# Moving the one-hot scratch (iota row and second-key mask) of the PEER gate build to other PSUM banks, and single-buffering the coefficient hand-off from ACT to DVE

A Trainium2 kernel in raw Bass, reviewed for correctness before it was run.

## The reference

~~~python
import math
import jax, jax.numpy as jnp
from jax import lax
import numpy as np
D_MODEL = 1024
BATCH = 1
SEQ = 256
DEPTH = 2
CHUNK = 64
PLE_DIM = 256
NORM_EPS = 1e-6
A_HEADS = 8
A_KV_HEADS = 2
A_GROUP = A_HEADS // A_KV_HEADS
A_HEAD_DIM = 64
A_WINDOW = 128
A_WINDOW_CHUNKS = A_WINDOW // CHUNK
ROPE_THETA = 10000.0
B_HEADS = 4
B_HEAD_DIM = 128
B_WIDTH = B_HEADS * B_HEAD_DIM
B_CONV = 4
C_WIDTH = 512
C_BLOCKS = 8
C_BLOCK_DIM = C_WIDTH // C_BLOCKS
C_CONV = 4
LRU_C = 8.0
PEER_HEADS = 8
PEER_NKEYS = 128
PEER_EXPERTS = PEER_NKEYS * PEER_NKEYS
PEER_QDIM = 256
PEER_HALF = PEER_QDIM // 2
PEER_TOPK = 16
PEER_TOKEN_BLOCK = 128
A_Q_DIM = A_HEADS * A_HEAD_DIM
A_KV_DIM = A_KV_HEADS * A_HEAD_DIM
IN_SIZES = (A_Q_DIM, A_KV_DIM, A_KV_DIM, 3 * B_WIDTH, B_HEADS, B_HEADS, B_WIDTH, C_WIDTH, C_WIDTH, D_MODEL, D_MODEL, D_MODEL)
IN_COLS = sum(IN_SIZES)
kernel_name = 'hybrid_swa_deltanet_rglru_peer_trunk'
def rmsnorm(x, w):
    xf = x.astype(jnp.float32)
    y = xf * lax.rsqrt(jnp.mean(xf * xf, axis=-1, keepdims=True) + NORM_EPS)
    return (y * w.astype(jnp.float32)).astype(x.dtype)
def l2norm(x):
    xf = x.astype(jnp.float32)
    return xf * lax.rsqrt(jnp.sum(xf * xf, axis=-1, keepdims=True) + NORM_EPS)
def causal_depthwise_conv(x, w):
    k, c = w.shape
    return lax.conv_general_dilated(x, w[:, None, :].astype(x.dtype), window_strides=(1,), padding=[(k - 1, 0)], dimension_numbers=('NWC', 'WIO', 'NWC'), feature_group_count=c)
def rope(x, positions):
    half = x.shape[-1] // 2
    inv_freq = ROPE_THETA ** (-jnp.arange(half, dtype=jnp.float32) / half)
    ang = positions.astype(jnp.float32)[..., None] * inv_freq
    cos = jnp.cos(ang)[:, :, None, :]
    sin = jnp.sin(ang)[:, :, None, :]
    xf = x.astype(jnp.float32)
    x1, x2 = xf[..., :half], xf[..., half:]
    return jnp.concatenate([x1 * cos - x2 * sin, x2 * cos + x1 * sin], axis=-1).astype(x.dtype)
def sink_softmax(scores, sink):
    m = jnp.maximum(jnp.max(scores, axis=-1, keepdims=True), sink)
    e = jnp.exp(scores - m)
    return e / (jnp.sum(e, axis=-1, keepdims=True) + jnp.exp(sink - m))
def sliding_window_sink_attention(q, k, v, sinks, positions):
    b, s = q.shape[:2]
    n = s // CHUNK
    q = rope(q, positions)
    k = rope(k, positions)
    qb = q.reshape(b, n, CHUNK, A_KV_HEADS, A_GROUP, A_HEAD_DIM)
    kc = k.reshape(b, n, CHUNK, A_KV_HEADS, A_HEAD_DIM)
    vc = v.reshape(b, n, CHUNK, A_KV_HEADS, A_HEAD_DIM)
    shifts = list(range(A_WINDOW_CHUNKS - 1, -1, -1))
    def shift_chunks(t, j):
        return jnp.pad(t, ((0, 0), (j, 0), (0, 0), (0, 0), (0, 0)))[:, :n]
    kb = jnp.concatenate([shift_chunks(kc, j) for j in shifts], axis=2)
    vb = jnp.concatenate([shift_chunks(vc, j) for j in shifts], axis=2)
    chunk_idx = jnp.arange(n)
    valid = jnp.concatenate([jnp.broadcast_to((chunk_idx >= j)[:, None], (n, CHUNK)) for j in shifts], axis=1)
    scores = jnp.einsum('bnqhgd,bnkhd->bnhgqk', qb, kb).astype(jnp.float32) * (A_HEAD_DIM ** -0.5)
    scores = jnp.where(valid[None, :, None, None, None, :], scores, -jnp.inf)
    sink = sinks.astype(jnp.float32).reshape(A_KV_HEADS, A_GROUP)[None, None, :, :, None, None]
    probs = sink_softmax(scores, sink)
    out = jnp.einsum('bnhgqk,bnkhd->bnqhgd', probs.astype(vb.dtype), vb)
    return out.reshape(b, s, A_HEADS * A_HEAD_DIM)
def gated_delta_rule(q, k, v, g, beta):
    b, s, h, dk = q.shape
    n = s // CHUNK
    f32 = jnp.float32
    def to_chunks(t):
        return t.astype(f32).reshape(b, n, CHUNK, h, -1).transpose(1, 0, 3, 2, 4)
    q = to_chunks(q) * (dk ** -0.5)
    k = to_chunks(k)
    v = to_chunks(v)
    g = g.astype(f32).reshape(b, n, CHUNK, h).transpose(1, 0, 3, 2)
    beta = beta.astype(f32).reshape(b, n, CHUNK, h).transpose(1, 0, 3, 2)
    g = jnp.cumsum(g, axis=-1)
    tril = jnp.tril(jnp.ones((CHUNK, CHUNK), dtype=bool))
    strict = jnp.tril(jnp.ones((CHUNK, CHUNK), dtype=bool), -1)
    decay = jnp.exp(jnp.where(tril, g[..., :, None] - g[..., None, :], -jnp.inf))
    k_beta = k * beta[..., None]
    lower = jnp.where(strict, jnp.einsum('nbhid,nbhjd->nbhij', k_beta, k) * decay, 0.0)
    eye = jnp.eye(CHUNK, dtype=f32)
    t_mat = lax.linalg.triangular_solve(eye + lower, jnp.broadcast_to(eye, lower.shape), left_side=True, lower=True, unit_diagonal=True)
    u = jnp.einsum('nbhij,nbhjd->nbhid', t_mat, v * beta[..., None])
    w = jnp.einsum('nbhij,nbhjd->nbhid', t_mat, k_beta * jnp.exp(g)[..., None])
    qk = jnp.einsum('nbhid,nbhjd->nbhij', q, k) * decay
    def step(state, inp):
        q_c, k_c, u_c, w_c, g_c, qk_c = inp
        v_new = u_c - jnp.einsum('bhck,bhkv->bhcv', w_c, state)
        o = jnp.einsum('bhck,bhkv->bhcv', q_c * jnp.exp(g_c)[..., None], state) + jnp.einsum('bhij,bhjv->bhiv', qk_c, v_new)
        g_last = g_c[..., -1:]
        state = state * jnp.exp(g_last)[..., None] + jnp.einsum('bhck,bhcv->bhkv', k_c * jnp.exp(g_last - g_c)[..., None], v_new)
        return state, o
    state0 = jnp.zeros((b, h, dk, v.shape[-1]), f32)
    _, o = lax.scan(step, state0, (q, k, u, w, g, qk))
    return o.transpose(1, 0, 3, 2, 4).reshape(b, s, h, -1)
def rg_lru(x, w_a, b_a, w_i, b_i, lam):
    b, s, w = x.shape
    f32 = jnp.float32
    xf = x.astype(f32)
    xg = xf.reshape(b, s, C_BLOCKS, C_BLOCK_DIM)
    r = jax.nn.sigmoid(jnp.einsum('bsnc,ncd->bsnd', xg, w_a.astype(f32)).reshape(b, s, w) + b_a.astype(f32))
    i = jax.nn.sigmoid(jnp.einsum('bsnc,ncd->bsnd', xg, w_i.astype(f32)).reshape(b, s, w) + b_i.astype(f32))
    log_a = -LRU_C * r * jax.nn.softplus(-lam.astype(f32))
    a = jnp.exp(log_a)
    u = jnp.sqrt(-jnp.expm1(2.0 * log_a)) * (i * xf)
    def combine(left, right):
        a1, h1 = left
        a2, h2 = right
        return a1 * a2, a2 * h1 + h2
    _, hs = lax.associative_scan(combine, (a, u), axis=1)
    return hs.astype(x.dtype)
def peer_ffn(x, w_q, sub_keys, u_tab, v_tab):
    b, s, d = x.shape
    t = b * s
    xt = x.reshape(t, d)
    q = (xt @ w_q).astype(jnp.float32).reshape(t, PEER_HEADS, 2, PEER_HALF)
    sub_scores = jnp.einsum('thsd,hsnd->thsn', q, sub_keys.astype(jnp.float32))
    top_s, top_i = lax.top_k(sub_scores, PEER_TOPK)
    cand = top_s[:, :, 0, :, None] + top_s[:, :, 1, None, :]
    best_s, best_j = lax.top_k(cand.reshape(t, PEER_HEADS, PEER_TOPK * PEER_TOPK), PEER_TOPK)
    idx1 = jnp.take_along_axis(top_i[:, :, 0], best_j // PEER_TOPK, axis=-1)
    idx2 = jnp.take_along_axis(top_i[:, :, 1], best_j % PEER_TOPK, axis=-1)
    experts = idx1 * PEER_NKEYS + idx2
    gates = jax.nn.softmax(best_s, axis=-1)
    nb = t // PEER_TOKEN_BLOCK
    def expert_block(args):
        xb, eb, gb = args
        act = jax.nn.gelu(jnp.einsum('thkd,td->thk', u_tab[eb], xb).astype(jnp.float32))
        coef = (act * gb).astype(v_tab.dtype)
        return jnp.einsum('thk,thkd->td', coef, v_tab[eb])
    out = lax.map(expert_block, (xt.reshape(nb, PEER_TOKEN_BLOCK, d), experts.reshape(nb, PEER_TOKEN_BLOCK, PEER_HEADS, PEER_TOPK), gates.reshape(nb, PEER_TOKEN_BLOCK, PEER_HEADS, PEER_TOPK)))
    return out.reshape(b, s, d).astype(x.dtype)
def hybrid_layer(h, p_i, positions, norm_mix, w_in, attn_sinks, dn_conv, dn_a_log, dn_dt_bias, dn_norm, lru_conv_w, lru_conv_b, lru_w_a, lru_b_a, lru_w_i, lru_b_i, lru_lambda, w_branch_a, w_branch_b, w_branch_c, w_out, norm_ffn, peer_w_q, peer_sub_keys, peer_u, peer_v, norm_ple, ple_w_gate, ple_w_proj):
    b, s, _ = h.shape
    n = rmsnorm(h, norm_mix)
    z = n @ w_in
    split_points = np.cumsum(IN_SIZES)[:-1].tolist()
    a_q, a_k, a_v, b_qkv, b_beta, b_alpha, b_gate, c_x, c_y, g_a, g_b, g_c = jnp.split(z, split_points, axis=-1)
    y_a = sliding_window_sink_attention(a_q.reshape(b, s, A_HEADS, A_HEAD_DIM), a_k.reshape(b, s, A_KV_HEADS, A_HEAD_DIM), a_v.reshape(b, s, A_KV_HEADS, A_HEAD_DIM), attn_sinks, positions)
    qkv = jax.nn.silu(causal_depthwise_conv(b_qkv, dn_conv))
    bq, bk, bv = jnp.split(qkv, 3, axis=-1)
    bq = l2norm(bq.reshape(b, s, B_HEADS, B_HEAD_DIM))
    bk = l2norm(bk.reshape(b, s, B_HEADS, B_HEAD_DIM))
    bv = bv.reshape(b, s, B_HEADS, B_HEAD_DIM)
    beta = jax.nn.sigmoid(b_beta.astype(jnp.float32))
    g = -jnp.exp(dn_a_log.astype(jnp.float32)) * jax.nn.softplus(b_alpha.astype(jnp.float32) + dn_dt_bias.astype(jnp.float32))
    o_b = gated_delta_rule(bq, bk, bv, g, beta).astype(h.dtype)
    o_b = rmsnorm(o_b, dn_norm) * jax.nn.silu(b_gate.reshape(b, s, B_HEADS, B_HEAD_DIM))
    y_b = o_b.reshape(b, s, B_WIDTH)
    xc = causal_depthwise_conv(c_x, lru_conv_w) + lru_conv_b
    y_c = rg_lru(xc, lru_w_a, lru_b_a, lru_w_i, lru_b_i, lru_lambda) * jax.nn.gelu(c_y)
    mixed = jax.nn.sigmoid(g_a) * (y_a @ w_branch_a) + jax.nn.sigmoid(g_b) * (y_b @ w_branch_b) + jax.nn.sigmoid(g_c) * (y_c @ w_branch_c)
    h = h + mixed @ w_out
    h = h + peer_ffn(rmsnorm(h, norm_ffn), peer_w_q, peer_sub_keys, peer_u, peer_v)
    h = h + jax.nn.sigmoid(rmsnorm(h, norm_ple) @ ple_w_gate) * (p_i @ ple_w_proj)
    return h
def setup_inputs(seed: int = 0) -> dict:
    key = jax.random.key(seed)
    ks = jax.random.split(key, 40)
    f32 = jnp.float32
    def normal(k, shape, scale):
        return jax.random.normal(k, shape, f32) * scale
    def gain(k, shape):
        return 1.0 + 0.02 * jax.random.normal(k, shape, f32)
    offsets = jax.random.randint(ks[2], (BATCH, 1), 0, 4096, dtype=jnp.int32)
    positions = offsets + jnp.arange(SEQ, dtype=jnp.int32)[None, :]
    lru_u = jax.random.uniform(ks[16], (DEPTH, C_WIDTH), f32, 0.9, 0.999)
    lru_s = lru_u ** (1.0 / LRU_C)
    dt = jnp.exp(jax.random.uniform(ks[8], (DEPTH, B_HEADS), f32, math.log(1e-3), math.log(0.1)))
    return {
        'x': normal(ks[0], (BATCH, SEQ, D_MODEL), 1.0),
        'p': normal(ks[1], (DEPTH, BATCH, SEQ, PLE_DIM), 1.0),
        'positions': positions,
        'norm_mix': gain(ks[3], (DEPTH, D_MODEL)),
        'w_in': normal(ks[4], (DEPTH, D_MODEL, IN_COLS), D_MODEL ** -0.5),
        'attn_sinks': normal(ks[5], (DEPTH, A_HEADS), 0.5),
        'dn_conv': normal(ks[6], (DEPTH, B_CONV, 3 * B_WIDTH), B_CONV ** -0.5),
        'dn_a_log': jnp.log(jax.random.uniform(ks[7], (DEPTH, B_HEADS), f32, 1.0, 16.0)),
        'dn_dt_bias': dt + jnp.log(-jnp.expm1(-dt)),
        'dn_norm': gain(ks[9], (DEPTH, B_HEAD_DIM)),
        'lru_conv_w': normal(ks[10], (DEPTH, C_CONV, C_WIDTH), C_CONV ** -0.5),
        'lru_conv_b': normal(ks[11], (DEPTH, C_WIDTH), 0.01),
        'lru_w_a': normal(ks[12], (DEPTH, C_BLOCKS, C_BLOCK_DIM, C_BLOCK_DIM), C_BLOCK_DIM ** -0.5),
        'lru_b_a': normal(ks[13], (DEPTH, C_WIDTH), 0.01),
        'lru_w_i': normal(ks[14], (DEPTH, C_BLOCKS, C_BLOCK_DIM, C_BLOCK_DIM), C_BLOCK_DIM ** -0.5),
        'lru_b_i': normal(ks[15], (DEPTH, C_WIDTH), 0.01),
        'lru_lambda': jnp.log(lru_s) - jnp.log1p(-lru_s),
        'w_branch_a': normal(ks[17], (DEPTH, A_Q_DIM, D_MODEL), A_Q_DIM ** -0.5),
        'w_branch_b': normal(ks[18], (DEPTH, B_WIDTH, D_MODEL), B_WIDTH ** -0.5),
        'w_branch_c': normal(ks[19], (DEPTH, C_WIDTH, D_MODEL), C_WIDTH ** -0.5),
        'w_out': normal(ks[20], (DEPTH, D_MODEL, D_MODEL), D_MODEL ** -0.5),
        'norm_ffn': gain(ks[21], (DEPTH, D_MODEL)),
        'peer_w_q': normal(ks[22], (DEPTH, D_MODEL, PEER_HEADS * PEER_QDIM), D_MODEL ** -0.5),
        'peer_sub_keys': normal(ks[23], (DEPTH, PEER_HEADS, 2, PEER_NKEYS, PEER_HALF), PEER_HALF ** -0.5),
        'peer_u': normal(ks[24], (DEPTH, PEER_EXPERTS, D_MODEL), D_MODEL ** -0.5),
        'peer_v': normal(ks[25], (DEPTH, PEER_EXPERTS, D_MODEL), PEER_HEADS ** -0.5),
        'norm_ple': gain(ks[26], (DEPTH, D_MODEL)),
        'ple_w_gate': normal(ks[27], (DEPTH, D_MODEL, D_MODEL), D_MODEL ** -0.5),
        'ple_w_proj': normal(ks[28], (DEPTH, PLE_DIM, D_MODEL), PLE_DIM ** -0.5),
        'norm_final': gain(ks[29], (D_MODEL,)),
    }
def reference(x, p, positions, norm_mix, w_in, attn_sinks, dn_conv, dn_a_log, dn_dt_bias, dn_norm, lru_conv_w, lru_conv_b, lru_w_a, lru_b_a, lru_w_i, lru_b_i, lru_lambda, w_branch_a, w_branch_b, w_branch_c, w_out, norm_ffn, peer_w_q, peer_sub_keys, peer_u, peer_v, norm_ple, ple_w_gate, ple_w_proj, norm_final):
    h = x
    for i in range(DEPTH):
        h = hybrid_layer(h, p[i], positions, norm_mix[i], w_in[i], attn_sinks[i], dn_conv[i], dn_a_log[i], dn_dt_bias[i], dn_norm[i], lru_conv_w[i], lru_conv_b[i], lru_w_a[i], lru_b_a[i], lru_w_i[i], lru_b_i[i], lru_lambda[i], w_branch_a[i], w_branch_b[i], w_branch_c[i], w_out[i], norm_ffn[i], peer_w_q[i], peer_sub_keys[i], peer_u[i], peer_v[i], norm_ple[i], ple_w_gate[i], ple_w_proj[i])
    return rmsnorm(h, norm_final)
_drawn_inputs = setup_inputs
def setup_inputs(seed=0):
    import zlib
    import numpy as np
    out = dict(_drawn_inputs(seed))
    spreads = {}
    factors = {'attn_sinks': 7.524,
     'lru_b_a': 26.841,
     'lru_b_i': 20.209,
     'norm_ple': 17.572,
     'norm_final': 8.545}
    for name, (base, spread) in spreads.items():
        noise = np.random.default_rng([zlib.crc32(name.encode()), seed]).standard_normal(out[name].shape)
        drawn = base * np.exp(spread * noise) if base else spread * noise
        out[name] = __import__('jax').numpy.asarray(drawn.astype(out[name].dtype))
    for name, factor in factors.items():
        out[name] = (out[name] * factor).astype(out[name].dtype)
    return out
~~~

## The kernel before

This version failed with a data race:

~~~text
PsumBankConflict: PSUM bank conflict (core 0): PE WRITE(bank6) and the earlier DVE READ(bank6) both use PSUM bank 6, partitions 0-31, and nothing orders them: the earlier instruction is DVE instruction #571 and engine PE is only synchronized with DVE instructions through #569. Two engines may not access one 2048-byte PSUM bank within the same 32-partition quadrant at the same time, reads included and whether or not their bytes overlap (here partitions 0-127 on DVE and 0-127 on PE): the bank is one single-ported RAM per partition and the hardware does not arbitrate. On trn2 the NEFF runs to completion and NRT reports TRAINIUM_NC_ERROR_TYPE_PSUM_COLLISION (NRT_EXEC_COMPLETED_WITH_ERR, code 1004), a colliding read can return corrupted data and a colliding Activation or DVE write is mostly dropped; measured for every pairing of a PE write, an Activation read or write and a DVE read or write in one block, clean across quadrants and across banks. Order the two with a semaphore wait, or put them on different banks. (neuron-cc's scheduler fences such pairs, in a pass concourse does not run; Tile serializes the accesses to each PSUM bank.)
Prior Instruction I-7383 : DVE TensorTensor out=[dt.bfloat16@hot1_1_57_set:[[512, 128], [1, 512]]] in=[dt.float32@route_set+4:[[768, 128], [1, 4], [0, 128]], dt.float32@bank6_set+256:[[512, 128], [0, 4], [1, 128]]] op=AluOpType.is_equal 
[cut]
~~~

Parts that the change does not touch are left out, as marked.

~~~python
from contextlib import ExitStack
import numpy as np
import concourse.bass as bass
from concourse import mybir
D_MODEL, SEQ, DEPTH, CHUNK = 1024, 256, 2, 64
A_HEADS, A_KV, A_DH = 8, 2, 64
B_HEADS, B_DH, C_WIDTH = 4, 128, 512
PLE_DIM = 256
HEADS, NKEYS, TOPK = 8, 128, 16
EPS = 1e-6
ROPE_THETA = 10000.0
LRU_C = 8.0
P = 128
KT = D_MODEL // P
MT_ = SEQ // P
RING = 4
HIGHS = 2
STREAM = ([f"bqkv{i}" for i in range(6)] + ["aq0", "aq1", "akv", "cx0", "cx1", "bg0", "lru", "bg1"]
          + ["cy0", "cy1"] + [f"ga{i}" for i in range(4)] + [f"gb{i}" for i in range(4)]
          + [f"gc{i}" for i in range(4)]
          + ["wa0", "wa1", "wc0", "wc1", "wb0", "wb1"] + [f"wo{i}" for i in range(4)]
          + [f"wq{i}" for i in range(8)] + ["keys"]
          + [f"u{i}" for i in range(64)] + [f"v{i}" for i in range(64)]
          + ["pp"] + [f"pg{i}" for i in range(4)])
NPAIR = len(STREAM)
AHEAD = 3
assert NPAIR % RING == 0 and NPAIR % HIGHS == 0 and DEPTH == 2
AT = {name: n for n, name in enumerate(STREAM)}
UNIT = {"bqkv": 0, "aq": 12, "ak": 16, "av": 17, "cx": 18, "bg": 22, "cy": 26, "ga": 30, "gb": 38, "gc": 46}
NUNIT = 54
PROJ = [name for name in STREAM[:AT["wa0"]] if name != "lru"]
USE = {name: n + (4 if AT[name] > AT["lru"] else 0) for n, name in enumerate(PROJ)}
# ... lines 33 to 36 left out
WHOLE = [AT[name] for name in ("lru", "keys", "pp")]
# ... lines 38 to 43 left out
CONST = {}
# ... lines 45 to 48 left out
NCONST = _at
MIXC = {}
# ... lines 51 to 55 left out
NMIXC = _at
SMALL = {}
# ... lines 58 to 63 left out
NSMALL = _at
def build_trunk(nc, stream, small_dram, p_dram, x_in, pos_in, const_in, mixc_dram, out):
    f32, f32r, i32, u32 = mybir.dt.float32, mybir.dt.float32r, mybir.dt.int32, mybir.dt.uint32
    bf16 = mybir.dt.bfloat16
    ALU = mybir.AluOpType
    ACT = mybir.ActivationFunctionType
    AX = mybir.AxisListType.X
    ADD, SUB, MUL, MAX = ALU.add, ALU.subtract, ALU.mult, ALU.max
    ctx = ExitStack()
    with ctx:
        start_of = {}
        def sb(name, shape, dt=f32):
            start_of[name] = (nc.sbuf_base + 31) // 32 * 32
            return ctx.enter_context(nc.sbuf_tensor(name, shape, dt))
# ... lines 78 to 99 left out
        bank = [ctx.enter_context(nc.psum_tensor(f"bank{i}", [P, 512], f32)) for i in range(8)]
        def c(name):
            a, b = CONST[name] if name in CONST else MIXC[name]
            return (const if name in CONST else mixc)[:, a:b]
        def s(name):
            a, b = SMALL[name]
            return small[:, a:b]
        def area(at, *shape):
# ... lines 108 to 113 left out
            return v
        def two(b):
            return bank[b][:, :].rearrange("p (u t) -> p u t", u=2)
        def four(b):
# ... lines 118 to 120 left out
        CV = NUNIT * SEQ
# ... lines 122 to 159 left out
        qt = area(Q0, 16, SEQ)
        sub = area(Q0 + 4096, 2, 2048)
        sub2 = area(Q0 + 8192, 2048)
        cand = area(Q0 + 12288, 2048)
        cand2 = area(Q0 + 14336, 2048)
        tops = area(Q0, 2, 256)
        topi = big[:, Q0 + 512:Q0 + 1024].bitcast(u32).rearrange("p (m k) -> p m k", m=2)
        best = area(Q0 + 1536, 2, P)
        besti = big[:, Q0 + 1792:Q0 + 2048].bitcast(u32).rearrange("p (m k) -> p m k", m=2)
        half = big[:, Q0 + 2048:Q0 + 2304].bitcast(u32).rearrange("p (m k) -> p m k", m=2)
        halff = area(Q0 + 2304, 2, P)
        picks = picks_[:, :, :].rearrange("p (m k) c -> p m k c", m=2)
        gsum = area(Q0 + 3328, 2, HEADS)
        mx = tiny[:, 0:16].rearrange("p (m a) -> p m a", m=2)
        nmx = tiny[:, 16:32].rearrange("p (m a) -> p m a", m=2)
        den = tiny[:, 32:48].rearrange("p (m a) -> p m a", m=2)
        esink = tiny[:, 48:64].rearrange("p (m a) -> p m a", m=2)
        sp = tiny[:, 64:76]
        sa, se, ss, ssq, spo = (tiny[:, 76 + 12 * i:88 + 12 * i] for i in range(5))
        beta = tiny[:, 136:144].rearrange("p (m a) -> p m a", m=2)
        ag = tiny[:, 144:152].rearrange("p (m a) -> p m a", m=2)
        gs = tiny[:, 152:184].rearrange("p (m k a) -> p m k a", m=2, k=4)
        egs = tiny[:, 184:216].rearrange("p (m k a) -> p m k a", m=2, k=4)
        bg_ = tiny[:, 216:224].rearrange("p (m a) -> p m a", m=2)
        nea = tiny[:, 224:228]
        lrs = tiny[:, 228:232]
        lrn = tiny[:, 232:236]
        rn = tiny[:, 240:256]
        on = tiny[:, 256:264]
        rq = tiny[:, 264:266]
        warm_ = tiny[:, 319:320]
        HALF = NKEYS // 2
        GROUPS = SEQ // 4
        iota_ps = bank[6][:, 256:256 + P]
        key2 = bank[7][:, 256:512].rearrange("p (k j) -> p k j", k=4)
        hot1 = [over_(f"hot1_{b}", [P, 4, P], bf16, "mixc", b * 768) for b in range(2)]
        hot2 = [over_(f"hot2_{b}", [P, 4, 3, HALF], bf16, "mixc", b * 768 + 384) for b in range(2)]
        gate3 = over_("gate3", [P, SEQ, 3], bf16, "picks")
        assert 2 * 768 <= NMIXC
        PLE_BANKS = (6, 7, 0, 1)
        def sem(name):
            return ctx.enter_context(nc.semaphore(name))
        slot = [sem(f"slot{i}") for i in range(RING)]
        names = """
            ple_in used coef_ready n_ready low_ready x_low sq_added squares sums rms_inv rstd_full
            hot_ready gates_full pj_free wba_low ba_full rot_full l2sq_ready l2_sums alpha_ready g_full
            roped vtok_ready l2_inv l2_full xc_ready lru_full g_dif qkn_ready scores_full masked gcb_full
            kk_full normed dec_exp pt_full level_ready pt_ready qk_full pv_full ya_ready inverse_ready
            x_full x_ready transpose_ready qkd_ready p_full tok_full tok_ready w_full w_ready qg_ready
            vn_full s_ready o_ready vn_ready s_full o_full br_read osq_ready osum_full o_inv o_spread
            sub_ready sub_full picks_ready tr_full v_full achain high_ready x_high h_new rms_ready
            conv_ready silu_ready wba_split sp_in sp_exp l2_root tanh_ready lru_a lru_sqrt rowmax_ready
            exps_ready g_exp dif_ready yc_ready o_root yb_ready exp_in exp_out vchain route_ready
            ones_ready""".split()
        S = {name: sem(name) for name in names}
        layer_sems = range(slot[0].num, S[names[-1]].num + 1)
        assert len(layer_sems) == RING + len(names)
        ahead = [sem(f"ahead{i}") for i in range(AHEAD)]
        small_in = sem("small_in")
        mixc_in = sem("mixc_in")
        io = sem("io")
        first = {name: sem(f"first_{name}") for name in ("squares", "sums", "root", "inv", "high", "low")}
        x_ready0 = sem("x_ready0")
        setup = sem("setup")
        setup2 = sem("setup2")
        angle = sem("angle")
        trig = sem("trig")
        stored = sem("stored")
# ... lines 228 to 248 left out
        with nc.Block() as block:
# ... lines 250 to 260 left out
            def _(dve):
# ... lines 262 to 275 left out
                o.link(nc.vector.tensor_scalar(turns, cosr, float(np.pi), float(2 * np.pi), ALU.is_gt, MUL))
                o.link(nc.vector.tensor_tensor(cosr, cosr, turns, SUB))
                top = 3.1415925
                nc.vector.tensor_scalar(rest, rest, -top, top, MAX, ALU.min).then_inc(angle, 1)
# ... lines 280 to 304 left out
            def _(act):
# ... lines 306 to 313 left out
                for unit in range(2):
                    cols = slice(unit * 1024, (unit + 1) * 1024)
                    nc.scalar.activation(high[0][:, cols], ring[0][:, cols], ACT.Copy).then_inc(first["high"], 1)
                act.wait_ge(first["sums"], 1)
                root_of(5).then_inc(first["root"], 1)
        with nc.Fori(0, DEPTH) as layer:
            with nc.Block() as block:
                @block.sync
                def _(sync):
# ... lines 323 to 327 left out
                    with sync.Fori(1, NPAIR // RING) as lap:
                        for i in range(RING):
                            sync.wait_ge(S["used"], (lap - 1) * (2 * RING) + 2 * (i + 1))
                            load(i, layer * NPAIR + lap * RING + i)
                    sync.wait_ge(S["coef_ready"], 2 * GROUPS)
                    sync.dma_start(mixc[:, :], mixc_dram).then_inc(mixc_in, 16)
                    sync.wait_ge(S["n_ready"], 12)
# ... lines 335 to 339 left out
                def _(pe):
                    mmul = nc.tensor.matmul
                    def arrived(pair, lap=None):
                        i, k = pair % RING, 16 * (pair // RING + (pair % RING >= AHEAD))
                        pe.wait_ge(slot[i], k if lap is None else lap * 16 + k)
                        return ring[i]
                    def parts(pair, unit, lap=None):
                        k = split_units(pair, unit)
                        if pair:
                            pe.wait_ge(S["low_ready"], k if lap is None else lap * (2 * RING) + k)
                        return high[pair % HIGHS], low[pair % RING]
                    def moving(name, step=None):
                        pe.wait_ge(S["x_low"], MOVING[name] + step + 1)
                    def product(dst, w, at, x_high, x_low, first, final, loose=False):
                        w_high, w_low = w[0][:, at:at + P], w[1][:, at:at + P]
                        mmul(dst, w_high, x_high, start=first, stop=False, skip_group_check=loose)
# ... lines 356 to 365 left out
                    def norm_spread(k, b):
                        pe.wait_ge(S["rms_inv"], k + 1)
                        spread(b).then_inc(S["rstd_full"], 1)
                    def gates(b, group):
                        pe.wait_ge(S["hot_ready"], group + 1)
                        for k in range(4):
                            for part_ in range(3):
                                last = mmul(bank[6 + b][:, k * HALF:(k + 1) * HALF], hot1[b][:, k, :],
                                            hot2[b][:, k, part_, :], start=part_ == 0, stop=part_ == 2)
                        last.then_inc(S["gates_full"], 1)
                    def project(name, lap=None, fresh=None, base=0, group=None):
                        pair, use = AT[name], USE[name]
                        if use >= 2:
                            pe.wait_ge(S["pj_free"], use - 1 if lap is None else lap * RING + (use - 1))
                        dst = two(base + use % 2)
                        if fresh:
# ... lines 382 to 670 left out
                    with pe.Fori(0, 8) as lap:
                        for i in range(RING):
                            project(f"u{32 + i}", lap, group=lap * (2 * RING) + 2 * i)
                    def values(v, lap=None, first=False, final=False, group=None):
                        pair = AT["v0"] + v
                        k = MOVING["coef"] + v + 1
                        for e in range(2):
                            if group is not None:
                                gates(e, group + e)
                            if not e:
                                pe.wait_ge(S["x_low"], k if lap is None else lap * RING + k)
                            w = parts(pair, e, lap)
                            at = 2 * (v % 4) + e
# ... lines 684 to 696 left out
                    for v in range(60, 63):
                        values(v)
                    pe.wait_ge(S["x_low"], MOVING["coef"] + 64)
                    last_parts = [parts(AT["v63"], e) for e in range(2)]
                    for t in range(KT):
# ... lines 702 to 726 left out
                def _(act):
                    A = nc.scalar.activation
                    o = Order(act, S["achain"])
                    def used(units, lap=None):
                        act.wait_ge(S["used"], units if lap is None else lap * (2 * RING) + units)
                    def split(pair, unit, lap=None):
                        if pair in WHOLE or pair > NPAIR:
                            return
                        if not unit:
# ... lines 736 to 740 left out
                            else:
                                act.wait_ge(slot[i], k if lap is None else lap * 16 + k)
                        if pair >= HIGHS:
                            used(2 * (pair - HIGHS) + unit + 1, lap)
                        cols = slice(unit * 1024, (unit + 1) * 1024)
                        A(high[pair % HIGHS][:, cols], ring[pair % RING][:, cols], ACT.Copy).then_inc(S["high_ready"], 1)
                    def empty(name, out_, func, lap=None, base=0):
                        pair, use = AT[name], USE[name]
                        split(pair + HIGHS, 0, lap)
                        used(2 * (pair + 1), lap)
                        A(out_, two(base + use % 2), func).then_inc(S["pj_free"], 1)
                        split(pair + HIGHS, 1, lap)
                    def split_moving(dst, src):
                        A(dst, src, ACT.Copy).then_inc(S["x_high"], 1)
                    def split_n(k, i):
                        act.wait_ge(S["n_ready"], 4 * (k - 1) + i + 1)
# ... lines 757 to 777 left out
                    def silu(i):
                        act.wait_ge(S["conv_ready"], i + 1)
                        A(cv[:, 2 * i:2 * i + 2, :], cv[:, 2 * i:2 * i + 2, :], ACT.Silu).then_inc(S["silu_ready"], 1)
                    A(wba_high[:, :], s("wba"), ACT.Copy).then_inc(S["wba_split"], 1)
                    fill("bqkv0", "bqkv1")
                    silu(0)
# ... lines 784 to 844 left out
                    for k, b in enumerate((7, 2)):
                        A(pt0[:, 4 * k:4 * k + 4, :], four(b), ACT.Copy).then_inc(S["pt_ready"], 1)
                    fill("ga2")
                    act.wait_ge(S["pt_full"], 2)
                    for b in range(4):
                        A(pt1[:, b // 2, (b % 2) * 512:(b % 2 + 1) * 512], bank[3 + b][:, :], ACT.Copy)\
                            .then_inc(S["pt_ready"], 1)
                    fill("ga3", "gb0", "gb1")
                    for level in range(1, 6):
                        for m in range(MT_):
                            act.wait_ge(S["x_full"], 2 * level + m + 1)
                            A(xx[:, m, :], bank[3 + m][:, :], ACT.Copy).then_inc(S["x_ready"], 1)
                    fill("gb2")
                    act.wait_ge(S["w_full"], 1)
                    for m, b in enumerate((7, 2)):
                        A(dec[:, m, :], bank[b][:, :], ACT.Copy, scale=-1.0).then_inc(S["w_ready"], 1)
                    fill("gb3", "gc0")
                    for ch in range(SEQ // CHUNK):
                        act.wait_ge(S["o_full"], ch + 1)
                        A(ob[:, :, ch * CHUNK:(ch + 1) * CHUNK],
                          bank[5 + ch % 2][:, 0:256].rearrange("p (a i) -> p a i", a=4), ACT.Copy)\
                            .then_inc(S["o_ready"], 1)
                        if ch < 3:
                            fill(f"gc{ch + 1}")
                            if ch == 2:
                                for i in range(2):
                                    split_moving(n_high[:, 2 * i:2 * i + 2, :], ya[:, 2 * i:2 * i + 2, :])
                    act.wait_ge(S["o_ready"], 4)
                    A(osq[:, :, :], ob[:, :, :], ACT.Square).then_inc(S["osq_ready"], 1)
                    act.wait_ge(S["yc_ready"], 1)
                    for i in range(2):
                        split_moving(n_high[:, 2 * i + 4:2 * i + 6, :], yc[:, 2 * i:2 * i + 2, :])
                    warm(ACT.Sqrt)
                    act.wait_ge(S["osum_full"], 1)
# ... lines 879 to 889 left out
                    wo0 = AT["wo0"]
                    for half_ in range(2):
                        split(wo0 + half_, 0)
                        split(wo0 + half_, 1)
                        act.wait_ge(S["br_read"], 5 + half_)
                        for i in (2 * half_, 2 * half_ + 1):
                            split_moving(n_high[:, 2 * i:2 * i + 2, :], mix[:, 2 * i:2 * i + 2, :])
                    for i in range(4):
                        if i:
                            square(0, i - 1)
                        split(wo0 + 2 + i, 0)
                        if i < 3:
                            split(wo0 + 2 + i, 1)
                    square(0, 3)
                    split(wo0 + 5, 1)
                    root(0, 6)
                    for i in range(4):
                        split_n(2, i)
                    for i in range(8):
                        empty(f"wq{i}", qt[:, 2 * i:2 * i + 2, :], ACT.Copy)
                    act.wait_ge(S["sub_full"], 1)
                    for k in range(8):
                        if k == 4:
                            used(2 * (AT["keys"] + 1))
                        A(sub[:, k // 4, (k % 4) * 512:(k % 4 + 1) * 512], bank[2 + k % 6][:, :], ACT.Copy)\
                            .then_inc(S["sub_ready"], 1)
                        if k == 3:
                            split(AT["u1"], 0)
                            split(AT["u1"], 1)
                    def gelus(laps, done):
                        with act.Fori(0, laps) as lap:
                            for i in range(done, done + RING):
                                empty(f"u{i}", act_h[:, bass.ds(lap * (2 * RING) + 2 * i, 2), :],
                                      ACT.Gelu_apprx_tanh, lap)
                    gelus(6, 0)
                    act.wait_ge(S["exp_in"], 1)
                    A(picks[:, :, 2, :], picks[:, :, 2, :], ACT.Exp).then_inc(S["exp_out"], 1)
                    gelus(2, 24)
                    act.wait_ge(S["picks_ready"], 2)
                    gelus(7, 32)
                    def coefs(i, lap=None):
                        src = act_h[:, 2 * i:2 * i + 2, :] if lap is None else \
                            act_h[:, bass.ds(lap * (2 * RING) + 2 * i, 2), :]
                        at = 2 * (i % 4)
                        A(two(i % 2), src, ACT.Copy)
                        split_moving(n_high[:, at:at + 2, :], src)
                    for i in range(60, 63):
                        empty(f"u{i}", act_h[:, 2 * i:2 * i + 2, :], ACT.Gelu_apprx_tanh)
                    split(AT["v1"], 0)
                    used(2 * AT["v0"])
                    A(act_h[:, 126:128, :], two(USE["u63"] % 2), ACT.Gelu_apprx_tanh).then_inc(S["pj_free"], 1)
                    act.wait_ge(S["coef_ready"], GROUPS)
                    act.wait_ge(S["pj_free"], USE["pg0"])
                    coefs(0)
                    split(AT["v1"], 1)
                    coefs(1)
                    def coefs_and_v(i, lap=None):
                        split(AT["v0"] + i, 0, lap)
                        coefs(i, lap)
                        split(AT["v0"] + i, 1, lap)
                    with act.Fori(0, 7) as lap:
                        for i in range(2, 6):
                            coefs_and_v(i, lap)
                    for i in range(30, 32):
                        coefs_and_v(i)
                    split(AT["v32"], 0)
                    split(AT["v32"], 1)
                    act.wait_ge(S["coef_ready"], 2 * GROUPS)
                    coefs(32)
                    coefs_and_v(33)
                    with act.Fori(0, 7) as lap:
                        for i in range(34, 38):
                            coefs_and_v(i, lap)
                    for i in range(62, 64):
                        coefs_and_v(i)
                    for i in range(3):
                        square(1, i)
                    split(AT["pg0"], 0)
# ... lines 968 to 979 left out
                def _(pool):
                    TT = nc.gpsimd.tensor_tensor
                    def lower(pair, lap=None):
                        for unit in range(2):
                            k = split_units(pair, unit)
                            pool.wait_ge(S["high_ready"], k if lap is None else lap * (2 * RING) + k)
                            cols = slice(unit * 1024, (unit + 1) * 1024)
                            TT(low[pair % RING][:, cols], ring[pair % RING][:, cols],
                               high[pair % HIGHS][:, cols].bitcast(f32), SUB).then_inc(S["low_ready"], 1)
                    def lower_all(first, end):
                        laps = (end - first) // RING
# ... lines 991 to 1000 left out
                def _(dve):
                    V = nc.vector
                    o = Order(dve, S["vchain"])
                    TS, TT, STT = V.tensor_scalar, V.tensor_tensor, V.scalar_tensor_tensor
# ... lines 1005 to 1008 left out
                    def used(name):
                        dve.wait_ge(S["used"], 2 * (AT[name] + 1))
                    def lower(name, step, dst, src, high_):
                        dve.wait_ge(S["x_high"], MOVING[name] + step + 1)
                        TT(dst, src, high_.bitcast(f32), SUB).then_inc(S["x_low"], 1)
                    def lower_n(name, i, src=n):
                        t = slice(2 * i, 2 * i + 2)
                        lower(name, i, n_low[:, t, :], src[:, t, :], n_high[:, t, :])
                    def add_squares(k, i):
                        dve.wait_ge(S["squares"], 4 * k + i + 1)
# ... lines 1019 to 1028 left out
                    def normalise(k, weight, b):
# ... lines 1030 to 1035 left out
                        lower_n(f"norm{k}", 3)
                    def conv(dst, src, w, bias=None):
                        units = range(len(src))
                        for u in units:
# ... lines 1040 to 1050 left out
                    dve.wait_ge(S["wba_split"], 1)
                    TT(wba_low[:, :], s("wba"), wba_high[:, :].bitcast(f32), SUB).then_inc(S["wba_low"], 1)
                    for i in range(6):
                        dve.wait_ge(S["pj_free"], i + 1)
# ... lines 1055 to 1100 left out
                    o.link(V.tensor_copy(gs, bank[3][:, 0:32].rearrange("p (m k a) -> p m k a", m=2, k=4)))
                    TT(gs[:, :, 1, :], gs[:, :, 1, :], gs[:, :, 0, :], SUB).then_inc(S["g_dif"], 1)
                    dve.wait_ge(S["l2_full"], 1)
                    dve.wait_ge(S["silu_ready"], 6)
# ... lines 1105 to 1108 left out
                    for m, (sc, mask, banks) in enumerate(((sc0, "mask0", (2, 3)), (sc1, "mask1", (4, 5, 6, 7)))):
# ... lines 1110 to 1118 left out
                        TS(nmx[:, m, :], mx[:, m, :], -1.0, None, MUL)
                        TT(esink[:, m, :], s("sink"), mx[:, m, :], SUB).then_inc(S["rowmax_ready"], 1)
                    dve.wait_ge(S["lru_sqrt"], 1)
                    TT(li[:, :, :], li[:, :, :], xc[:, :, :], MUL)
# ... lines 1123 to 1179 left out
                    for level in range(1, 6):
# ... lines 1181 to 1183 left out
                        for m, b in enumerate((7, 2)):
                            dve.wait_ge(S["p_full"], 2 * level - 1 + m)
                            if level < 5:
                                TT(mm_[:, m, :], mm_[:, m, :], bank[5 + m][:, :], SUB).then_inc(S["inverse_ready"], 1)
                            TT(mt[:, m, :], mt[:, m, :], bank[b][:, :], SUB).then_inc(S["transpose_ready"], 1)
                    dve.wait_ge(S["tok_full"], 1)
                    for m in range(MT_):
# ... lines 1191 to 1218 left out
                    for q, (name, g0) in enumerate((("wa0", 30), ("wa1", 34), ("wc0", 46), ("wc1", 50),
# ... lines 1220 to 1238 left out
                        if q == 1:
                            dve.wait_ge(S["o_spread"], 1)
                            for k, b in enumerate((7, 2)):
                                last = TT(ob[:, 2 * k:2 * k + 2, :], ob[:, 2 * k:2 * k + 2, :], two(b), MUL)
                            last.then_inc(S["yb_ready"], 1)
                            for i in range(2):
# ... lines 1245 to 1249 left out
                    for i, bk in enumerate((7, 2, 3, 4)):
                        used(f"wo{i}")
                        TT(h[:, 2 * i:2 * i + 2, :], h[:, 2 * i:2 * i + 2, :], two(bk), ADD).then_inc(S["h_new"], 1)
                        if i < 3:
                            add_squares(0, i)
# ... lines 1255 to 1275 left out
                    tops_ps, topf_ps, iota16 = bank[2][:, 0:256], bank[2][:, 256:512], bank[3][:, 0:TOPK]
                    V.tensor_copy(iota16, c("iota")[:, 0:TOPK])
                    shape4 = [P, HEADS, TOPK, TOPK]
                    for m in range(MT_):
# ... lines 1280 to 1291 left out
                        for side in range(2):
                            if side == 0:
                                o.link(TS(half[:, m, :], besti[:, m, :], 4, None, ALU.logical_shift_right))
                            else:
                                o.link(TS(half[:, m, :], besti[:, m, :], 15, None, ALU.bitwise_and))
                            o.link(V.tensor_copy(halff[:, m, :], half[:, m, :]))
                            flat = cand.rearrange("p (k c) -> p k c", c=TOPK)
                            o.link(TT(flat, along(halff[:, m, :], TOPK), over(iota16, P), ALU.is_equal))
                            o.link(TT(pairs, pairs, keys_[:, :, side, :].unsqueeze(2).to_broadcast(shape4), MUL))
                            o.link(V.tensor_reduce(picks[:, m, side, :], flat, AX, ADD))
                        bests = best[:, m, :].rearrange("p (h k) -> p h k", k=TOPK)
                        gate = picks[:, m, 2, :].rearrange("p (h k) -> p h k", k=TOPK)
                        last = TT(gate, bests, bests[:, :, 0:1].to_broadcast([P, HEADS, TOPK]), SUB)
                        if m == 0:
                            o.link(last)
                    last.then_inc(S["exp_in"], 1)
                    dve.wait_ge(S["exp_out"], 1)
                    for m in range(MT_):
                        gate = picks[:, m, 2, :].rearrange("p (h k) -> p h k", k=TOPK)
                        o.link(V.tensor_reduce(gsum[:, m, :], gate, AX, ADD))
                        o.link(V.reciprocal(gsum[:, m, :], gsum[:, m, :]))
                        TT(gate, gate, along(gsum[:, m, :], TOPK), MUL).then_inc(S["picks_ready"], 1)
                    dve.wait_ge(S["tr_full"], 1)
                    for m in range(MT_):
                        last = V.tensor_copy(route[:, :, m * P:(m + 1) * P], four(6 + m)[:, 0:3, :])
                    last.then_inc(S["route_ready"], 1)
                    dve.wait_ge(S["route_ready"], 1)
                    rest = route[:, 2, :]
                    for k in range(3):
                        o.link(V.tensor_copy(gate3[:, :, k], rest))
                        if k < 2:
                            o.link(TT(rest, rest, gate3[:, :, k], SUB))
                    by_token = act_h[:, :, :].rearrange("p j t -> p t j")
                    o.link(V.tensor_copy(iota_ps, c("iota")))
                    def key(k, token, count):
                        return route[:, k, bass.ds(token, 4)].unsqueeze(2).to_broadcast([P, 4, count])
                    def hot(b, half_, group, token):
                        if not isinstance(group, int) or group:
                            dve.wait_ge(S["hot_ready"], group)
                        TT(key2, key(1, token, HALF), over(iota_ps[:, half_ * HALF:(half_ + 1) * HALF], 4),
                           ALU.is_equal).then_inc(S["ones_ready"], 1)
                        TT(hot1[b][:, :, :], key(0, token, P), over(iota_ps, 4), ALU.is_equal)
                        dve.wait_ge(S["ones_ready"], group + 1)
                        shape = [P, 4, 3, HALF]
                        TT(hot2[b][:, :, :, :], key2.unsqueeze(2).to_broadcast(shape),
                           gate3[:, bass.ds(token, 4), :].unsqueeze(3).to_broadcast(shape), MUL)                            .then_inc(S["hot_ready"], 1)
                    def coefficients(b, half_, group, token):
                        dve.wait_ge(S["gates_full"], group + 1)
                        acts = by_token[:, bass.ds(token, 4), half_ * HALF:(half_ + 1) * HALF]
                        TT(acts, bank[6 + b][:, 0:4 * HALF].rearrange("p (k j) -> p k j", k=4), acts, MUL)\
                            .then_inc(S["coef_ready"], 1)
                    for b in range(2):
                        hot(b, 0, b, 4 * b)
                    dve.wait_ge(S["pj_free"], USE["u32"])
                    with dve.Fori(0, GROUPS // 2 - 1) as it:
                        for b in range(2):
                            coefficients(b, 0, it * 2 + b, it * 8 + 4 * b)
                            hot(b, 0, it * 2 + (2 + b), it * 8 + (8 + 4 * b))
                    for b in range(2):
                        coefficients(b, 0, GROUPS - 2 + b, SEQ - 8 + 4 * b)
                        hot(b, 1, GROUPS + b, 4 * b)
                    def coef_low(i, lap=None):
                        t = slice(2 * (i % 4), 2 * (i % 4) + 2)
                        k = MOVING["coef"] + i + 1
                        dve.wait_ge(S["x_high"], k if lap is None else lap * RING + k)
                        TT(n_low[:, t, :], two(i % 2), n_high[:, t, :].bitcast(f32), SUB).then_inc(S["x_low"], 1)
                    for i in range(2):
                        coef_low(i)
                    dve.wait_ge(S["pj_free"], USE["pg0"])
                    with dve.Fori(0, 7) as lap:
                        for i in range(4):
                            for b in range(2):
                                g = 2 * i + b
                                coefficients(b, 1, lap * 8 + (GROUPS + g), lap * 32 + 4 * g)
                                hot(b, 1, lap * 8 + (GROUPS + g + 2), lap * 32 + (4 * g + 8))
                            coef_low(i + 2, lap)
                    for i in range(4):
                        for b in range(2):
                            g = 56 + 2 * i + b
                            coefficients(b, 1, GROUPS + g, 4 * g)
                            if g + 2 < GROUPS:
                                hot(b, 1, GROUPS + g + 2, 4 * g + 8)
                        if i < 2:
                            coef_low(30 + i)
                    for i in range(32, 34):
                        coef_low(i)
                    with dve.Fori(0, 7) as lap:
                        for i in range(34, 38):
                            coef_low(i, lap)
                    for i in range(62, 64):
                        coef_low(i)
                    for i in range(4):
                        if i < 3:
                            dve.wait_ge(S["v_full"], i + 1)
                        else:
                            used("v63")
                        TT(h[:, 2 * i:2 * i + 2, :], h[:, 2 * i:2 * i + 2, :], two(2 + i), ADD).then_inc(S["h_new"], 1)
                        if i:
                            add_squares(1, i - 1)
                    invert(1)
                    dve.wait_ge(S["rstd_full"], 2)
                    normalise(3, "n_ple", 2)
                    used("pp")
                    for i in range(4):
                        dve.wait_ge(S["pj_free"], USE["pg0"] + i + 1)
                        o.link(TT(mixt, two(PLE_BANKS[i]), z[:, 2 * i:2 * i + 2, :], MUL))
                        last = TT(h[:, 2 * i:2 * i + 2, :], h[:, 2 * i:2 * i + 2, :], mixt, ADD)
                        last.then_inc(S["h_new"], 1)
                        dve.wait_ge(S["h_new"], 9 + i)
                        if i < 3:
                            add_squares(2, i)
                    invert(2)
            nc.all_engine_barrier(sems_to_clear=layer_sems)
        with nc.Block() as block:
            @block.vector
# ... lines 1407 to 1412 left out
            def _(sync):
                for half_ in range(2):
                    sync.wait_ge(S["n_ready"], 4 * half_ + 4)
                    sync.dma_start(out[:, 4 * half_:4 * half_ + 4, :], n[:, 4 * half_:4 * half_ + 4, :])\
                        .then_inc(stored_out, 16)
                sync.wait_ge(stored_out, 32)
                for done in [small_in, mixc_in] + ahead:
                    sync.wait_ge(done, 16 * (DEPTH + 1))
def constants():
# ... lines 1422 to 1426 left out
    def put(name, value):
        a, b = CONST[name] if name in CONST else MIXC[name]
        (out if name in CONST else mixc)[:, a:b] = value
    put("ident", np.eye(P))
    put("ones", 1.0)
# ... lines 1432 to 1443 left out
    for m, name in enumerate(("mask0", "mask1")):
        q, k = (m * P + p)[:, None] // CHUNK, np.arange((m + 1) * P)[None, :] // CHUNK
        put(name, np.where((k == q) | (k == q - 1), 0.0, -1e30))
    put("iota", p[None, :])
    put("freq", (ROPE_THETA ** (-np.arange(half, dtype=f) / f(half))).astype(f)[p % half][:, None])
    put("sign", np.where(p % A_DH < half, -1.0, 1.0)[:, None])
# ... lines 1450 to 1515 left out
def kernel(**inputs):
# ... lines 1517 to 1520 left out
    aps = {name: nc.dram_tensor(f"in_{name}", a.shape, mybir.dt.from_np(a.dtype), kind="ExternalInput").ap()
           for name, a in arrays.items()}
    out = nc.dram_tensor("out", (P, KT, SEQ), mybir.dt.float32, kind="ExternalOutput").ap()
# ... lines 1524 to 1529 left out
~~~

## The change

The gate matmuls own banks 6 and 7, so the iota row and the `key2` mask that DVE uses to build the one-hot operands move to a bank PE is not using. While the `u` experts are projected into banks 0 and 1 that bank is 2; while the `v` experts accumulate in banks 2 to 5 it is bank 1. To free bank 1 in the second phase, ACT hands every coefficient pair to DVE through bank 0 alone. ACT waits on `x_low` for the previous pair to be consumed before it overwrites that bank.

~~~diff
--- before.py
+++ after.py
@@ -189,10 +189,9 @@
         rq = tiny[:, 264:266]
         warm_ = tiny[:, 319:320]
         HALF = NKEYS // 2
         GROUPS = SEQ // 4
-        iota_ps = bank[6][:, 256:256 + P]
-        key2 = bank[7][:, 256:512].rearrange("p (k j) -> p k j", k=4)
+        FREE_BANK = (2, 1)
         hot1 = [over_(f"hot1_{b}", [P, 4, P], bf16, "mixc", b * 768) for b in range(2)]
         hot2 = [over_(f"hot2_{b}", [P, 4, 3, HALF], bf16, "mixc", b * 768 + 384) for b in range(2)]
         gate3 = over_("gate3", [P, SEQ, 3], bf16, "picks")
         assert 2 * 768 <= NMIXC
@@ -930,9 +929,12 @@
                     def coefs(i, lap=None):
                         src = act_h[:, 2 * i:2 * i + 2, :] if lap is None else \
                             act_h[:, bass.ds(lap * (2 * RING) + 2 * i, 2), :]
                         at = 2 * (i % 4)
-                        A(two(i % 2), src, ACT.Copy)
+                        if i:
+                            k = MOVING["coef"] + i
+                            act.wait_ge(S["x_low"], k if lap is None else lap * RING + k)
+                        A(two(0), src, ACT.Copy)
                         split_moving(n_high[:, at:at + 2, :], src)
                     for i in range(60, 63):
                         empty(f"u{i}", act_h[:, 2 * i:2 * i + 2, :], ACT.Gelu_apprx_tanh)
                     split(AT["v1"], 0)
@@ -1321,12 +1323,14 @@
                         o.link(V.tensor_copy(gate3[:, :, k], rest))
                         if k < 2:
                             o.link(TT(rest, rest, gate3[:, :, k], SUB))
                     by_token = act_h[:, :, :].rearrange("p j t -> p t j")
-                    o.link(V.tensor_copy(iota_ps, c("iota")))
+                    o.link(V.tensor_copy(bank[FREE_BANK[0]][:, 0:P], c("iota")))
                     def key(k, token, count):
                         return route[:, k, bass.ds(token, 4)].unsqueeze(2).to_broadcast([P, 4, count])
-                    def hot(b, half_, group, token):
+                    def hot(b, half_, group, token, during):
+                        free = bank[FREE_BANK[during]]
+                        iota_ps, key2 = free[:, 0:P], free[:, 256:512].rearrange("p (k j) -> p k j", k=4)
                         if not isinstance(group, int) or group:
                             dve.wait_ge(S["hot_ready"], group)
                         TT(key2, key(1, token, HALF), over(iota_ps[:, half_ * HALF:(half_ + 1) * HALF], 4),
                            ALU.is_equal).then_inc(S["ones_ready"], 1)
@@ -1340,38 +1344,39 @@
                         acts = by_token[:, bass.ds(token, 4), half_ * HALF:(half_ + 1) * HALF]
                         TT(acts, bank[6 + b][:, 0:4 * HALF].rearrange("p (k j) -> p k j", k=4), acts, MUL)\
                             .then_inc(S["coef_ready"], 1)
                     for b in range(2):
-                        hot(b, 0, b, 4 * b)
+                        hot(b, 0, b, 4 * b, 0)
                     dve.wait_ge(S["pj_free"], USE["u32"])
                     with dve.Fori(0, GROUPS // 2 - 1) as it:
                         for b in range(2):
                             coefficients(b, 0, it * 2 + b, it * 8 + 4 * b)
-                            hot(b, 0, it * 2 + (2 + b), it * 8 + (8 + 4 * b))
+                            hot(b, 0, it * 2 + (2 + b), it * 8 + (8 + 4 * b), 0)
                     for b in range(2):
                         coefficients(b, 0, GROUPS - 2 + b, SEQ - 8 + 4 * b)
-                        hot(b, 1, GROUPS + b, 4 * b)
+                        hot(b, 1, GROUPS + b, 4 * b, 0)
                     def coef_low(i, lap=None):
                         t = slice(2 * (i % 4), 2 * (i % 4) + 2)
                         k = MOVING["coef"] + i + 1
                         dve.wait_ge(S["x_high"], k if lap is None else lap * RING + k)
-                        TT(n_low[:, t, :], two(i % 2), n_high[:, t, :].bitcast(f32), SUB).then_inc(S["x_low"], 1)
+                        TT(n_low[:, t, :], two(0), n_high[:, t, :].bitcast(f32), SUB).then_inc(S["x_low"], 1)
                     for i in range(2):
                         coef_low(i)
                     dve.wait_ge(S["pj_free"], USE["pg0"])
+                    o.link(V.tensor_copy(bank[FREE_BANK[1]][:, 0:P], c("iota")))
                     with dve.Fori(0, 7) as lap:
                         for i in range(4):
                             for b in range(2):
                                 g = 2 * i + b
                                 coefficients(b, 1, lap * 8 + (GROUPS + g), lap * 32 + 4 * g)
-                                hot(b, 1, lap * 8 + (GROUPS + g + 2), lap * 32 + (4 * g + 8))
+                                hot(b, 1, lap * 8 + (GROUPS + g + 2), lap * 32 + (4 * g + 8), 1)
                             coef_low(i + 2, lap)
                     for i in range(4):
                         for b in range(2):
                             g = 56 + 2 * i + b
                             coefficients(b, 1, GROUPS + g, 4 * g)
                             if g + 2 < GROUPS:
-                                hot(b, 1, GROUPS + g + 2, 4 * g + 8)
+                                hot(b, 1, GROUPS + g + 2, 4 * g + 8, 1)
                         if i < 2:
                             coef_low(30 + i)
                     for i in range(32, 34):
                         coef_low(i)
~~~

## The check

The check is the build for the chip, then a run in the instruction-level simulator with its race detector on. The run must end, and the outputs must be finite and agree with the reference within bounds. The ways it can end:

A. it passes
B. a data race: two accesses to the same memory (SBUF, PSUM or DRAM) that nothing orders, a PSUM bank conflict among them
C. a semaphore race: a wait that different increments can meet, or an increment or clear that is not ordered with a wait and can change what the wait sees
D. deadlock or hang: instructions wait on each other for ever, whether the build finds the cycle, the simulator stops, or the run times out
E. NaN or inf turns up in an output or on the way
F. wrong values: finite, but they differ from the reference by more than the check allows
G. a read of memory that was never written or still holds another tile's data, or an access out of bounds
H. the build refuses the kernel: no space, an operand or instruction that the hardware rules do not allow, or a check of the builder such as low-precision accumulation
I. the chip stops the program with an error

## The review, before the run

The old failure was PE writing gates into bank 6 while DVE read `iota_ps` from it. With the move, DVE touches banks 6 and 7 in this phase only through `route` and `coefficients`. The gates for group g+2 wait on `hot_ready` g+3, which DVE raises after `coefficients` for g. That pair is ordered.

**Bank 2, first phase.**
- DVE already kept `tops_ps` and `topf_ps` there, so it holds the bank after the sub-scores.
- PE then uses banks 0 and 1 for `u`, and banks 6 and 7 for transposes and gates.
- The iota copy follows the earlier DVE reads of `tops_ps` and `topf_ps`, which are themselves `o.link`s, and as an `o.link` too it precedes the first `hot`.
- Hots 64 and 65 still use bank 2 (`hot(b, 1, GROUPS + b, 4 * b, 0)`). `values` writes banks 2 to 5 only after `x_low` reaches `MOVING["coef"] + 1`. `coef_low(0)` raises that count and follows both hots on DVE. Safe.

**Bank 1, second phase.**
- The second iota copy follows `dve.wait_ge(S["pj_free"], USE["pg0"])`, so ACT has emptied u63 and PE's projections are over.
- No `coefs` writes bank 1 any longer.
- PE next needs it for `PLE_BANKS`, after its own gates for group 127 and after `x_low` at `MOVING["coef"] + 64`. Both come after the last `hot`.

**Bank 0, single buffer.**
- `coefs(i)` waits for `MOVING["coef"] + i`, which is the count after `coef_low(i-1)`. In the loops, `lap * RING + k` advances by 4 per trip, matching four `coef_low` calls.
- `coefs(0)` needs no such wait, because ACT has waited for `pj_free` and nothing on DVE reads bank 0 before it.
- The read by `coef_low(i)` follows `x_high`, raised by the ACT instruction after the PSUM write.

**Deadlock.**
- `coefs(1)` needs `coef_low(0)`, which needs only `coefs(0)` and the first half's gates.
- In the steady state, `coefs(i)` needs `coef_low(i-1)`, which sits after the coefficients of groups 64+2(i-3) and 65+2(i-3). If `values(v)` carries gates 64+2v and 65+2v, those matmuls lie in `values(i-3)`.
- `split(AT["v0"] + i, 0)` already waits for part of `values(i-2)`, so the new wait adds no cycle.
- At the seams, `coefs(30)` needs `coef_low(29)`, the last of the seven trips. `coefs(31)` needs `coef_low(30)` in the tail, and `coefs(32)` needs `coef_low(31)`. All are issued before they are needed.

**Counts.**
- Hots number 2 + 62 + 2 + 56 + 6 = 128. Coefficients number 62 + 2 + 56 + 8 = 128.
- `ones_ready` rises once per hot and is waited on at `group + 1`.
- The extra `o.link` lies outside any inner loop, so the static chain count holds.
- `x_low` in this phase is raised by DVE alone, so the new ACT wait has one source.

**Reuse of `key2`.** Each hot first waits `hot_ready >= group`, so the previous `hot2` has finished reading it. The switch from bank 2 to bank 1 happens at group 66, after the new iota copy is linked.

**Operand rules.** Each changed `TT` has one PSUM input. The Trainium skill's PSUM page allows VectorE at most one, and PSUM writes must be of a 4-byte dtype; the iota and `key2` writes are fp32. `key2` fills columns 256 to 511 and iota columns 0 to 127 before any read.

**PSUM accumulation.** The same page says VectorE writes leave the accumulate bits alone. The scratch left in bank 2 is therefore harmless provided `values` opens its groups with `start`; those lines are not shown.

**Least trust.** The second `tensor_copy` reads `c("iota")` after the hots have overwritten parts of the first 1536 columns of `mixc`. If `iota` lay in those parts of `MIXC` and not in `CONST`, the second `tensor_copy` would read another tile's data instead of the row. The table is not shown. The split looks like mixer-only constants, and `iota` serves the PEER stage, so `CONST` is likely. The previous run also stopped at the second group's one-hots, so everything later in this gate path is unproven.

Chances: A 68, B 9, C 2, D 5, E 1, F 11, G 2, H 2, I 0.

Forecast: A

## The result

The version passed the check.

## Why

The earlier run names the fault this change had to remove. DVE was writing a `hot1_1` operand and reading the iota row in bank 6 (`bank6_set+256`). PE wrote gates into bank 6, synchronised with DVE only through #569. That is two instructions before #571, which fits the `hot_ready` increment of the preceding group. Columns 0–255 and 256 onward did not overlap, but the bank was shared. The new version keeps the scratch out of banks 6 and 7, and the run passed.

**Banks 6 and 7.** What remains there in the gate loops is PE writing gates and `coefficients` reading them. `gates` waits for `S["hot_ready"], group + 1`. DVE issues `hot` for group g+2 after `coefficients` for g, so the increment that releases PE's rewrite comes after the read.

**Bank 2, up to group 65.** PE's first `values` product needs `x_low` at `MOVING["coef"] + 1`. `coef_low(0)` raises it, and DVE issues that after `hot(b, 1, GROUPS + b, 4 * b, 0)`. Had groups 66 and 67 also been given bank 2, DVE could have read it while PE accumulated expert output there (not run).

**Bank 1, from group 66.** The second iota copy stands after both `coef_low` calls and after `dve.wait_ge(S["pj_free"], USE["pg0"])`. `coef_low(1)` waits for an `x_high` that ACT raises after emptying u63, so the copy is ordered twice over. Moved above the two `coef_low` calls and that wait, it would have had no order against ACT's read of the last projection in that bank (not run). PE's later use of bank 1 through `PLE_BANKS` follows `x_low` at `MOVING["coef"] + 64`, which DVE raises after the last `hot`.

**Bank 0, now a single buffer.** This is the tightest count.
- `split(AT["v0"] + i, 0)` waits until the first unit of `values(i-2)` is used, and that unit waited for `coef_low(i-2)`. This already protected two alternating banks.
- One bank needs `coef_low(i-1)`, and the new wait asks for exactly `MOVING["coef"] + i`.
- One less would leave ACT's write unordered with DVE's read of the previous pair, except at `coefs(32)`, where the wait for `coef_ready` at `2 * GROUPS` comes after `coef_low(31)`.
- One more would make `coefs(i)` wait for `coef_low(i)`, which itself waits for the `x_high` that `coefs(i)` raises. That is a deadlock. Neither variant was run.
- In the loops `lap * RING + k` advances by four, as do the four `coef_low` calls per trip. Both engines walk 0, 1, 2–29, 30, 31, 32, 33, 34–61, 62, 63.

**No cycle from the new wait.** `coef_low(i-1)` follows coefficients of groups 64+2(i-3) and 65+2(i-3) for i from 3 to 32. If `values(v)` carries gates 64+2v and 65+2v, PE has issued those in `values(i-3)`, before the unit that the split waits for.

**The iota source.** The second copy reads `c("iota")` after the one-hot tiles were laid over parts of `mixc` columns 0–1535. Correct output means the row was intact. It therefore lies in `CONST`, or at least outside that overlay.

The evidence does not settle what serialising ACT and DVE on one bank costs in time. The call sites that pass `group` to `values` and the table behind `MOVING` are left out above, so the gate placement is inferred from `gates(e, group + e)` and the fact that the run ended.

## On a chip

The run checked order and values in the simulator, with the detection of PSUM bank conflicts on, but no chip run is shown. The activation results (gelu, exp) come from table approximations, according to the Trainium skill's page "ScalarE: Activation LUTs", so how close the chip's values come to the reference remains open. Nothing shown gives the time on a chip.

## The review in hindsight

The forecast was right. The deciding step was the count on bank 0: the review matched `MOVING["coef"] + i` to the value after `coef_low(i-1)` and checked the step of four per trip. It then looked for a cycle through the gates of `values(i-3)`. The bank 2 to bank 1 handover was placed correctly at group 66.

One reason was weak. For `coefs(0)` it wrote that "nothing on DVE reads bank 0 before it", which the printed lines cannot show for the whole layer. A printed line that orders it is `act.wait_ge(S["coef_ready"], GROUPS)`: DVE raises the 64th increment after everything it did earlier, so any older DVE read of bank 0 is finished.

It also did not say why two banks could do without the new wait. The existing split wait covered `coef_low(i-2)` only, and seeing that would have shown that the new wait was needed.

Its stated worry, the second read of `c("iota")`, was a fair one and is closed by the correct result.

## What to carry to other kernels

Scratch in an unused part of a PSUM bank can still conflict with another engine that uses the same bank and quadrant when nothing orders the two; the Trainium skill's page "PSUM — Partial Sum Buffer" says to guard by bank and quadrant, not by address. When scratch moves, list the bank's other users in each phase and find the wait that separates the last old use from the first new one. When a two-deep hand-off becomes one-deep, work out which earlier read the existing waits cover: the new wait must cover the immediately preceding consumer and must not ask for the current one.
